# A change to a kernel

A Trainium2 kernel in raw Bass. Each change is traced through the code before it is run; then its result is given, and at the end why.

## The inputs

From the reference program:

~~~python
D_MODEL = 1024
BATCH = 1
SEQ = 1024
DEPTH = 2
DEC_BATCH = 8
DEC_SEQ = 1
PAST_LEN = 2048
PAGE_SIZE = 128
D_A = D_MODEL // 2
HEAD_A = 64
H_A = D_A // HEAD_A
W_LORA = 32
A_LORA = 64
G_LORA = 96
RWKV_COLS = 3 * D_A + W_LORA + A_LORA + G_LORA
D_B = D_MODEL - D_A
HEAD_B = 64
H_B = D_B // HEAD_B
KV_HEADS = 2
Q_PER_KV = H_B // KV_HEADS
SWA_COLS = D_B + 2 * KV_HEADS * HEAD_B
PROJ_COLS = RWKV_COLS + SWA_COLS
WINDOW = 128
N_BUCKETS = 32
MAX_EXACT = 16
REL_MAX_DIST = 128
POOL_WINDOWS = (2, 4, 8, 16)
N_POOL_GROUPS = len(POOL_WINDOWS)
POOL_GROUP = D_MODEL // N_POOL_GROUPS
POOL_KEEP = max(POOL_WINDOWS) - 1
N_EXPERTS = 16
N_GROUPS = 4
EXPERTS_PER_GROUP = N_EXPERTS // N_GROUPS
TOP_K = 2
D_FF = 256
N_EVEN = (DEPTH + 1) // 2
N_ODD = DEPTH // 2
ALPHA = (2.0 * DEPTH) ** 0.25
BETA = (8.0 * DEPTH) ** -0.25
LN_EPS = 1e-5
LNX_EPS = 64e-5
NEG_INF = -1e30
kernel_name = 'hybrid_rwkv7_swa_pool_moe_step'
~~~

The reference program's inputs, by name, type and shape:

~~~text
x_prompt: float32 [1, 1024, 1024]
x_sample: float32 [8, 1, 1024]
state_rwkv: float32 [1, 8, 8, 64, 64]
state_shift: float32 [1, 8, 1024]
cache_swa_k: float32 [1, 8, 128, 2, 64]
cache_swa_v: float32 [1, 8, 128, 2, 64]
state_pool: float32 [1, 8, 15, 1024]
w_in: float32 [1, 1024, 2496]
tshift_mu: float32 [1, 1728]
decay_w0: float32 [1, 512]
decay_w2: float32 [1, 32, 512]
iclr_a0: float32 [1, 512]
iclr_a2: float32 [1, 64, 512]
gate_w2: float32 [1, 96, 512]
k_k: float32 [1, 512]
k_a: float32 [1, 512]
r_k: float32 [1, 8, 64]
lnx_g: float32 [1, 512]
lnx_b: float32 [1, 512]
attn_sinks: float32 [1, 8]
rel_bias: float32 [32, 8]
w_out: float32 [1, 1024, 1024]
w_pool: float32 [1, 4, 256, 256]
pool_scale: float32 [1, 1024]
ln_mix_g: float32 [2, 1024]
ln_mix_b: float32 [2, 1024]
ln_ffn_g: float32 [2, 1024]
ln_ffn_b: float32 [2, 1024]
w_router: float32 [1024, 16]
b_router: float32 [16]
w_ex_gate: float32 [2, 16, 1024, 256]
w_ex_up: float32 [2, 16, 1024, 256]
w_ex_down: float32 [2, 16, 256, 1024]
~~~

## The kernel

This version passes the check below. Parts that the changes do not touch are left out, as marked.

~~~python
from contextlib import ExitStack
import math
import concourse.bass as bass
from concourse import mybir
import numpy as np
F32 = mybir.dt.float32
I32 = mybir.dt.int32
U32 = mybir.dt.uint32
ACT = mybir.ActivationFunctionType
ALU = mybir.AluOpType
AX = mybir.AxisListType.X
P = 128
D = 1024
KD = D // P
# ... lines 15 to 18 left out
TC = TT + NS
# ... lines 20 to 22 left out
HD = 64
# ... lines 24 to 40 left out
CH = 64
# ... lines 42 to 57 left out
class Linked:
    def __init__(self, eng, sem):
        self.eng, self.sem, self.n = eng, sem, 0
    def __call__(self, ins):
        ins.then_inc(self.sem, 1)
        self.n += 1
        self.eng.wait_ge(self.sem, self.n)
# ... lines 65 to 79 left out
    def sem(self, name):
        self.sems.append(self.nc.alloc_semaphore(f"{self.stage}_{name}"))
        return self.sems[-1]
# ... lines 83 to 86 left out
def project_attend(nc, io, pr, A, B, U, pq, vec, keep, const):
# ... lines 88 to 117 left out
    with Memory(nc, "pj") as m:
        xt = A[:, 0:3, 0:D]
        xT = m.sb("xT", [P, KD, 1 + TC])
        w = m.sb("w", [P, NW, KD, HW])
# ... lines 122 to 147 left out
        pb = m.psum("pb", [P, 8, 512])
        s_x = [m.sem(f"x{i}") for i in range(3)]
        s_w = [m.sem(f"w{i}") for i in range(NW)]
        s_id = m.sem("ident")
# ... lines 152 to 165 left out
        s_sq = m.sem("squares")
# ... lines 167 to 173 left out
        names = ("sink v_tr v_cp bias_rd sc masked neg ex inv prob_v prob_a ptr pcp o y out k0"
                 " k_in v_in s_in kt ktc qc ssc sscc tr mx sex spr tr2 tr2c so sy").split()
# ... lines 176 to 187 left out
        def of_block(at, first):
            n, step = divmod(at - first, 3)
            return (n, step) if 0 <= n < NT else (None, None)
        @block.sync
        def _(sp):
# ... lines 193 to 211 left out
            sp.dma_start(const["ident"][:, :], io["c_ident"]).then_inc(s_id, 16)
            for i in range(TILES):
                if i >= 3:
                    sp.wait_ge(s_tr, i - 2)
                if i < NT:
                    sp.dma_start(xt[:, i % 3, :], xp[P * i:P * i + P, :]).then_inc(s_x[i % 3], 16)
                else:
                    sp.dma_start(xt[0:NS, i % 3, :], io["x_sample"][:, 0, :]).then_inc(s_x[i % 3], 16)
                    sp.dma_start(xt[NS:2 * NS, i % 3, :], io["state_shift"][0]).then_inc(s_x[i % 3], 16)
# ... lines 221 to 265 left out
        def _(pe):
            ident = const["ident"]
            pe.wait_ge(s_id, 16)
            for i in range(TILES):
# ... lines 270 to 273 left out
                for k in range(KD):
                    b = pb[:, 2 * (i % 2) + k // 4, 128 * (k % 4):128 * (k % 4) + n]
                    last = nc.tensor.transpose(b, xt[0:n, i % 3, 128 * k:128 * k + 128], ident[0:n, 0:n])
# ... lines 277 to 401 left out
            for i, (k_slab, c0, mrows, tile) in enumerate(tiles):
                if i % 2 == 0:
                    pe.wait_ge(s_w[k_slab % NW], arrived[k_slab])
                for third, (_, _, _, tn) in enumerate(thirds):
# ... lines 406 to 416 left out
                    if tile == 13:
                        for k in range(KD // 2):
                            for half in range(2):
                                kk = KD // 2 * half + k
                                last = nc.tensor.matmul(product(at)[AL * half:AL * half + AL, 0:tn],
                                                        w[:, k_slab % NW, kk, c0:c0 + AL], xT[:, kk, x0:x0 + tn],
                                                        start=(k == 0), stop=(k == KD // 2 - 1))
                    for k in range(KD if tile != 13 else 0):
                        last = nc.tensor.matmul(product(at)[:, 0:tn], w[:, k_slab % NW, k, c0:c0 + mrows], xT[:, k, x0:x0 + tn],
                                                start=(k == 0), stop=(k == KD - 1))
# ... lines 427 to 436 left out
                    for c in range(2 * (at - NORMS), 2 * (at - NORMS) + 2):
                        if 0 <= c < 12:
                            pe.wait_ge(s_sq, c // 3 + 1)
                            pe.wait_ge(q["masked"], 4 * NT)
                            small_product(const["head_ones"][:, :], A[:, c // 3, :], c % 3)
# ... lines 442 to 453 left out
        def take_xT(eng, copy, par):
            for i in range(par, TILES, 2):
                n = P if i < NT else 2 * NS
                eng.wait_ge(s_tr, i + 1)
                src = pb[:, 2 * par:2 * par + 2, :].rearrange("p b (k t) -> p (b k) t", k=4)[:, :, 0:n]
                copy(xT[:, :, 1 + P * i:1 + P * i + n], src).then_inc(s_xT[par], 1)
        def copy_qkv(eng, copy, at):
            t0, _, n, _ = thirds[at % 3]
            eng.wait_ge(s_mm, at + 1)
            copy(pq[:, tiles[at // 3][3] - 14, 1 + t0:1 + t0 + n], product(at)[:, 1:1 + n]).then_inc(s_cp[at % 2], 1)
        @block.scalar
        def _(act):
            take_xT(act, nc.scalar.copy, 0)
# ... lines 467 to 493 left out
            def keys_out():
                act.wait_ge(q["v_tr"], 1)
                nc.scalar.copy(kv_out[:, 0, :], pb[:, 2, P:2 * P]).then_inc(q["k0"], 1)
                nc.scalar.copy(smp[:, 0, :], pb[0:NS, 2, 2 * P:3 * P]).then_inc(q["k0"], 1)
                nc.scalar.copy(smp[:, 1, :], pb[0:NS, 2, 0:P]).then_inc(q["k0"], 1)
                act.wait_ge(q["v_cp"], 1)
                nc.scalar.copy(kv_out[:, 1, :], vt[:, NT - 1, :]).then_inc(q["k0"], 1)
# ... lines 501 to 515 left out
            def probs(n, mm):
# ... lines 517 to 521 left out
                nc.scalar.copy(pT[:, 2 * mm:2 * mm + 2, j0:2, :], src[:, :, j0:2, :]).then_inc(q["pcp"], 1)
            def take_y(n):
                act.wait_ge(q["o"], n + 1)
                nc.scalar.copy(pq[:, 0:QPK, 1 + P * n:1 + P * n + P], pb[:, 6, :].rearrange("p (m t) -> p m t", m=QPK))\
                    .then_inc(q["y"], 1)
            def sample_keys(half):
                act.wait_ge(q["kt"], half + 1)
                nc.scalar.copy(kcT[:, 4 * half:4 * half + 4, :], pb[:, 7, :].rearrange("p (b k) -> p b k", b=4)).then_inc(q["ktc"], 1)
# ... lines 530 to 533 left out
            def sample_taken():
                act.wait_ge(q["so"], 2)
                for v in range(KVH):
                    own = slice(64 * v, 64 * v + 64)
                    last = nc.scalar.copy(pq[own, 0:QPK, S0C:S0C + NS].rearrange("p m b -> p b m"),
# ... lines 539 to 552 left out
            for i, (_, _, mrows, tile) in enumerate(tiles):
                for third, (t0, _, n, _) in enumerate(thirds):
# ... lines 555 to 557 left out
                    if i < PLAIN:
                        if at % 2 == 0:
                            copy_qkv(act, nc.scalar.copy, at)
# ... lines 561 to 564 left out
                    if at == 2:
                        act.wait_ge(s_bp, 1)
                        nc.scalar.copy(row, pb[0:H, 7, 0:VW]).then_inc(s_bc, 1)
# ... lines 568 to 734 left out
        def _(pool):
# ... lines 736 to 739 left out
            nc.gpsimd.memset(xT[:, :, 0:1], 0.0)
# ... lines 741 to 756 left out
def rwkv_chunks(nc, io, pr, A, B, U_, pq, w_swa, s_swa, const):
    HALF = CH // 2
    NLEV = 5
    with Memory(nc, "rc") as m:
# ... lines 761 to 766 left out
        first = m.sb("first_blocks", [P, 2, 4, 2, CH])
# ... lines 768 to 777 left out
        S = pq[:, 4:6, :].rearrange("p t s -> p (t s)")[:, 0:HR * HD].rearrange("p (i j) -> p i j", j=HD)
# ... lines 779 to 788 left out
        pb = m.psum("pb", [P, 8, 512])
        names = ("ex ft bke er erc vr vrc ab bka x0 xe0 xe0b lc rr rrc z zc x xe xt xc mv mvc as asc u uc"
                 " sd s sc y yc start so soc out"
                 " pre st rows_tr rows_cp rows_wr rows_rd step0 step1 ys yd ydr ytr").split()
        q = {k: m.sem(k) for k in names}
        block = m.block()
        ident = const["ident"]
# ... lines 796 to 828 left out
        def _(act):
# ... lines 830 to 837 left out
            def take_x(n, lev):
                act.wait_ge(q["xt"], NLEV * n + lev + 1)
                if lev == 0:
                    nc.scalar.copy(flat(X[:, :, :, :]), columns(0, 0, CH)).then_inc(q["xc"], 1)
                else:
                    nc.scalar.copy(halves_of(flat(X[:, :, :, :]), lev - 1, 0), halves_of(columns(0, 0, CH), lev - 1, 0))\
                        .then_inc(q["xc"], 1)
            def take_y(n):
                act.wait_ge(q["y"], n + 1)
                nc.scalar.copy(A[:, :, tile_cols(n)], pb[:, 3, :].rearrange("p (t s) -> p t s", t=4)).then_inc(q["yc"], 1)
            def take_end_rows(n, ch):
# ... lines 849 to 851 left out
                nc.scalar.copy(ends_r[:, ch, :], pb[:, 4 + ch, :]).then_inc(q["erc"], 1)
            def take_values(n):
                act.wait_ge(q["vr"], n + 1)
                for ch in range(2):
                    to = fr(1 - ch)
                    nc.scalar.copy(UV[to, n % 2, ch, :], pb[to, 3, :]).then_inc(q["vrc"], 1)
            def take_mv(n):
# ... lines 859 to 861 left out
                nc.scalar.copy(MV[:, :], pb[:, 3, :]).then_inc(q["mvc"], 1)
            def take_u(n, ch):
                own = fr(ch)
                act.wait_ge(q["u"], 2 * n + ch + 1)
                nc.scalar.copy(UV[own, n % 2, ch, :], pb[own, 2, :]).then_inc(q["uc"], 1)
            def take_sample_rows(j):
                act.wait_ge(q["rows_tr"], j + 1)
                nc.scalar.copy(vrow[j], pb[0:NS, 2, :]).then_inc(q["rows_cp"], 1)
# ... lines 870 to 906 left out
            nc.scalar.copy(So, pb[0:HD, 0, :].rearrange("p (h j) -> p h j", h=HA)).then_inc(q["soc"], 1)
            act.wait_ge(q["ytr"], 1)
            nc.scalar.copy(A[:, :, T:TT], pb[:, 1, 0:4 * NS].rearrange("p (t b) -> p t b", t=4))
        @block.gpsimd
        def _(pool):
# ... lines 912 to 924 left out
            def first_inverse(n):
# ... lines 926 to 930 left out
                tt(XT[own, n % 2, :, :, :].rearrange("p t a s -> p a t s"), first[own, :, :, 1, :],
                   const["eye"][own, :].unsqueeze(1).unsqueeze(1).to_broadcast([CH, 2, 4, CH]), ALU.add).then_inc(q["xe0b"], 1)
# ... lines 933 to 945 left out
        def _(pe):
# ... lines 947 to 980 left out
            def transposed(n, lev):
# ... lines 982 to 998 left out
                last.then_inc(q["xt"], 1)
# ... lines 1000 to 1042 left out
            def values(n):
                pe.wait_ge(q["vrc"], 2 * n + 2)
                for h in range(HA):
                    for ch in range(2):
                        o, hc = fr(1 - ch), slice(HD * h, HD * h + HD)
                        last = mm(pb[fr(ch), 3, hc], first[o, h % 2, h // 2, ch, :], UV[o, n % 2, ch, hc],
# ... lines 1049 to 1059 left out
            def inverse_applied(n, ch):
# ... lines 1061 to 1063 left out
                for h in range(HA):
                    hc = slice(HD * h, HD * h + HD)
                    last = mm(pb[own, 2, hc], XT[own, n % 2, h // 2, h % 2, :], MVAS[own, hc], start=True, stop=True)
# ... lines 1067 to 1076 left out
            def state_update(n, ch):
                pe.wait_ge(q["uc"], 2 * n + ch + 1)
                pe.wait_ge(q["erc"], 2 * n + 2)
                for t in range(4):
                    for par in range(2):
                        hc = hcol(par, t)
                        last = mm(pb[fr(par), 2, HD * t:HD * t + HD], ends_r[:, ch, hc:hc + HD],
                                  UV[:, n % 2, ch, hc:hc + HD], start=True, stop=True)
                last.then_inc(q["s"], 1)
            def output(n):
                for t in range(4):
                    for ch in range(2):
                        for par in range(2):
                            hc, at = hcol(par, t), P * t + CH * ch
                            last = mm(pb[fr(par), 3, at:at + CH], UV[:, n % 2, ch, hc:hc + HD], RT[:, n % 2, par, t, ch, :],
# ... lines 1092 to 1176 left out
        def _(dve):
            tt = nc.vector.tensor_tensor
            def eight(name):
                w = const[name].shape[-1]
                return const[name][:, :].unsqueeze(1).to_broadcast([P, 8, w])
            def take_b_k_by_a(n):
# ... lines 1183 to 1186 left out
                tt(first[:, :, :, :, :].rearrange("p a t c s -> p (a t) (c s)"),
                   pb[:, 4:6, :].rearrange("p a (t s) -> p (a t) s", t=4), eight("first"), ALU.mult).then_inc(q["x0"], 1)
            def first_inverse(n):
# ... lines 1190 to 1193 left out
                tt(XT[own, n % 2, :, :, :].rearrange("p t a s -> p a t s"), first[own, :, :, 0, :],
                   const["eye"][own, :].unsqueeze(1).unsqueeze(1).to_broadcast([CH, 2, 4, CH]), ALU.add).then_inc(q["xe0"], 1)
# ... lines 1196 to 1202 left out
            def take_z(n, lev):
                dve.wait_ge(q["z"], NLEV * n + lev + 1)
                both = columns(6, 0, HALF).unsqueeze(2).to_broadcast([P, 8, 2, HALF])
                of_head = const[f"lev{lev + 1}T"][:, :].rearrange("p (a b) -> p a b", a=2)
# ... lines 1207 to 1336 left out
def router_columns(pe, bank, wr, xT, n):
    for k in range(KD):
        g = k % RG
        last = pe.matmul(bank[RW * g:RW * g + RW, 0:n], wr[:, k, :], xT[:, k, 0:n], start=(k < RG), stop=(k + RG >= KD))
    return last
def group_sums(pool, eng, sel, ident, sem):
    eng.tensor_tensor(sel[:, :], ident[0:RG * RW, 0:E], ident[0:RG * RW, RW:RW + E], ALU.add).then_inc(sem, 1)
    pool.wait_ge(sem, 1)
    eng.tensor_tensor(sel[:, :], sel[:, :], ident[0:RG * RW, 2 * RW:2 * RW + E], ALU.add).then_inc(sem, 1)
class PoolMixInputs:
    def __init__(self, nc, io, m, late):
        self.sem = m.sem("pool_mix_inputs")
        self.g_ffn, self.b_ffn, self.g_mix, self.b_mix = [late[:, i, :] for i in range(4)]
        self.w, self.scale = m.sb("w_pool", [P, KD, 256]), m.sb("pool_scale", [P, D])
        self.wr = m.sb("w_router", [P, KD, RW])
        self.hist = m.sb("history", [NS * KEEP, D])
        self.band, self.first = m.sb("band", [P, 4, P]), m.sb("band_first", [P, 4, P])
        self.before = m.sb("band_before", [P, 4, 16])
# ... lines 1355 to 1363 left out
        for t, name in ((self.band, "band"), (self.first, "band_first"), (self.before, "band_before"),
# ... lines 1365 to 1367 left out
def combine_pool_mix(nc, io, xr, gates, slots, lg, pm, s_stored, const):
    ORDER = [NT] + list(range(NT))
    with Memory(nc, "cm") as m:
        r = m.sb("expert_rows", [P, TILES, 2, D])
        feats = m.sb("pooled", [P, 2, KD, P])
        xT = m.sb("xT", [P, KD, P])
# ... lines 1374 to 1379 left out
        pb = m.psum("pb", [P, 8, 512])
        LN = "res st var root rs g x".split()
        qa = {k: m.sem(f"a_{k}") for k in LN}
        qb = {k: m.sem(f"b_{k}") for k in LN}
        q = {k: m.sem(k) for k in "eps alpha sel first wscaled band feats tr cp rp rpc rl ev zero keep".split()}
# ... lines 1385 to 1392 left out
        def _(pool):
# ... lines 1394 to 1403 left out
            nc.gpsimd.tensor_scalar(alpha_i[:, :], const["ident"][:, :], ALPHA, None, ALU.mult).then_inc(q["alpha"], 1)
            group_sums(pool, nc.gpsimd, sel, const["ident"], q["sel"])
# ... lines 1406 to 1419 left out
        def _(pe):
            mm = nc.tensor.matmul
            pe.wait_ge(pm.sem, pm.all)
            def band(j):
# ... lines 1424 to 1427 left out
                for k in range(KD):
# ... lines 1429 to 1433 left out
                    elif i == 0:
                        last = mm(o, xr[:, 0, f], pm.first[:, gi, :], start=True, stop=True)
# ... lines 1436 to 1454 left out
            def transposes(j):
# ... lines 1456 to 1460 left out
                for k in range(KD):
                    last = nc.tensor.transpose(pb[:, 4 + k // 4, P * (k % 4):P * (k % 4) + n], xr[0:n, i, P * k:P * k + P],
                                               const["ident"][0:n, 0:n])
                last.then_inc(q["tr"], 1)
            def router(j):
# ... lines 1466 to 1468 left out
                router_columns(nc.tensor, pb[:, 6, :], pm.wr, xT, rows(ORDER[j])).then_inc(q["rp"], 1)
# ... lines 1470 to 1489 left out
        def _(act):
            act.wait_ge(q["eps"], 1)
            def first_gate(j):
# ... lines 1493 to 1495 left out
                nc.scalar.activation(r[0:n, i, 0, :], r[0:n, i, 0, :], ACT.Identity,
                                     scale=gates[0:n, i, 0:1]).then_inc(q["first"], 1)
            def copy_x(j):
                n = rows(ORDER[j])
                act.wait_ge(q["tr"], j + 1)
                if j:
                    act.wait_ge(q["rp"], j)
                nc.scalar.copy(xT[:, :, 0:n], pb[:, 4:6, :].rearrange("p b (k t) -> p (b k) t", k=4)[:, :, 0:n])\
                    .then_inc(q["cp"], 1)
            def copy_feats(j):
# ... lines 1506 to 1509 left out
                nc.scalar.copy(feats[:, j % 2, :, 0:n], pb[:, 0:2, :].rearrange("p b (k t) -> p (b k) t", k=4)[:, :, 0:n])\
                    .then_inc(q["feats"], 1)
            def copy_parts(j):
# ... lines 1513 to 1516 left out
                nc.scalar.copy(part[:, 0:n], pb[0:RG * RW, 6, 0:n]).then_inc(q["rpc"], 1)
            first_gate(0)
            for s in steps:
                if live(s - 3):
                    copy_x(s - 3)
# ... lines 1522 to 1532 left out
        def _(dve):
# ... lines 1534 to 1540 left out
            def gather_residual(j):
# ... lines 1542 to 1544 left out
                dve.wait_ge(q["first"], j + 1)
# ... lines 1546 to 1574 left out
        last = nc.vector.bn_stats(s[0:n, 6 * h:6 * h + 6], src[:, 512 * h:512 * h + 512])
# ... lines 1576 to 1595 left out
def mix_out(nc, io, pr, ya, pq, vec, w_swa, s_swa, xr, lg, s_stored, tables, const):
    LAG = 2
    SWA, RWKV = (4, 5, 6, 7), (0, 1, 2, 3)
    with Memory(nc, "mo0") as m:
        w = m.sb("w", [P, 4, D])
        g2 = m.sb("gate_w2", [GL, DA])
        wr = m.sb("w_router", [P, KD, RW])
# ... lines 1603 to 1607 left out
        xT = m.sb("xT", [P, KD, P])
        sq = m.sb("squares", [P, 4, P])
# ... lines 1610 to 1615 left out
        pb = m.psum("pb", [P, 8, 512])
        q = {k: m.sem(k) for k in ("in g2 w_rwkv0 w_rwkv1 mm res st var root rs g x tr cp sel rp rpc rl ev eps zero"
                                   " mu d sq vy sd rkk rk bo bv gt gc chain rd yd pick cg cgc").split()}
# ... lines 1619 to 1646 left out
        def _(pool):
# ... lines 1648 to 1656 left out
            nc.gpsimd.memset(const["lnx_eps"][:, :], LNX_EPS).then_inc(q["eps"], 1)
# ... lines 1658 to 1665 left out
            group_sums(pool, nc.gpsimd, sel, const["ident"], q["sel"])
            pool.wait_ge(q["sel"], 2)
            nc.gpsimd.memset(lg[:, NT, :], 0.0).then_inc(q["zero"], 1)
            ident = const["ident"]
# ... lines 1670 to 1677 left out
        def _(pe):
            mm = nc.tensor.matmul
            ones = const["head_ones"][:, :]
# ... lines 1681 to 1735 left out
            def transpose_x(i):
                n = rows(i)
                pe.wait_ge(q["x"], i + 1)
                if i:
                    pe.wait_ge(q["cp"], i)
                for k in range(KD):
                    last = nc.tensor.transpose(pb[:, 4 + k // 4, P * (k % 4):P * (k % 4) + n], xr[0:n, i, P * k:P * k + P],
                                               const["ident"][0:n, 0:n])
                last.then_inc(q["tr"], 1)
            def router(i):
# ... lines 1746 to 1751 left out
                router_columns(nc.tensor, pb[:, 6, :], wr, xT, rows(i)).then_inc(q["rp"], 1)
# ... lines 1753 to 1803 left out
        def _(act):
# ... lines 1805 to 1811 left out
            def deviations(j):
                act.wait_ge(q["vy"], j + 1)
                nc.scalar.activation(sq[:, :, 0:rows(j)], bank(j), ACT.Sqrt, scale=1.0 / HD, bias=const["lnx_eps"][:, :])\
                    .then_inc(q["sd"], 1)
            def copy_gates(j):
# ... lines 1817 to 1819 left out
                nc.scalar.copy(gate[:, :, 0:rows(j)], bank(j)).then_inc(q["gc"], 1)
            def copy_x(i):
                n = rows(i)
                act.wait_ge(q["tr"], i + 1)
                if i:
                    act.wait_ge(q["rp"], i)
                nc.scalar.copy(xT[:, :, 0:n], pb[:, 4:6, :].rearrange("p b (k t) -> p (b k) t", k=4)[:, :, 0:n])\
                    .then_inc(q["cp"], 1)
            def copy_parts(i):
# ... lines 1829 to 1832 left out
                nc.scalar.copy(part[:, 0:n], pb[0:RG * RW, 6, 0:n]).then_inc(q["rpc"], 1)
# ... lines 1834 to 1836 left out
            for i in range(TILES + LAG):
                if i >= LAG:
                    copy_x(i - LAG)
# ... lines 1840 to 1846 left out
                if i == NT:
                    act.wait_ge(q["cg"], 1)
                    act.wait_ge(q["res"], NT)
                    nc.scalar.copy(groups, pb[:, 0:2, :].rearrange("p b n -> p (b n)")).then_inc(q["cgc"], 1)
# ... lines 1851 to 1910 left out
        self.sem = m.sem("tables")
# ... lines 1912 to 1916 left out
def load_gate_up(sp, io, layer, e, u, weights):
    wgu, wd, s_w = weights
    for k in range(0, KD, KD // 2):
        sp.dma_start(wgu[:, u, k:k + KD // 2, :],
                     io["w_ex_gate_up"][layer][bass.ds(e, 1), :, k:k + KD // 2, :].rearrange("a p k f -> p (a k) f"))\
            .then_inc(s_w[u], 16)
def load_down(sp, io, layer, e, u, weights):
    wgu, wd, s_w = weights
    sp.dma_start(wd[:, u, :, :], io["w_ex_down_by_row"][layer][bass.ds(e, 1)].rearrange("a p k n -> p (a k) n"))\
        .then_inc(s_w[u], 16)
def keep_busy(nc, bank, ident, times):
    for _ in range(times):
        nc.tensor.matmul(bank[:, 0:P], ident[:, :], ident[:, :], start=True, stop=True)
def experts(nc, io, layer, xr, lg, gates, slots, table, weights, tables, stored, const, ahead, s_ahead):
    with Memory(nc, f"ex{layer}") as m:
        wgu, wd, s_w = weights
        p = m.sb("probs", [P, TILES, E])
        w16 = m.sb("work", [P, TILES, E])
        best = m.sb("best", [P, 2, TILES, E])
        A = m.sb("assigned", [P, TILES, E])
        slot = m.sb("slot", [P, TILES, E])
        upto = m.sb("counts_upto", [P, E, TILES])
        t9 = m.sb("per_token", [P, 8, TILES])
        gs = m.sb("group", [P, 6, TILES, NG])
        nb = m.sb("blocks_per_expert", [P, 4, E])
        tf = m.sb("table_f", [P, T_LEN])
        token = m.sb("token_of_slot", [P, NBLK + 1], U32)
        now = m.sb("tokens_now", [P, 3], U32)
        lane_u = m.sb("lane_of_slot", [P, TILES, 2], U32)
        padded = m.sb("padded_counts", [P, E], U32)
        group_sum = m.sb("group_sum", [RG * RW, RW])
        t = tables.t
        s_stored, n_stored = stored
        rows_ax = m.sb("x_rows", [P, 4, D])
        xs, ax = rows_ax[:, 0:2, :], rows_ax[:, 2:4, :]
        xT = m.sb("xT", [P, KD, P])
        h = m.sb("hidden", [P, 2, FF])
        hT = m.sb("hiddenT", [P, 2, P])
        y = m.sb("y_rows", [P, D])
        x_last = xT[:, :, :].rearrange("p k t -> p (k t)")
        lists = rows_ax[:, 1:4, :].rearrange("p u d -> p (u d)")
        at_lane = [lists[:, TILES * P * c:TILES * P * (c + 1)].rearrange("p (t l) -> p t l", t=TILES) for c in range(2)]
        in_block = lists[:, 2 * TILES * P:2 * TILES * (P + RW)].rearrange("p (c t b) -> p c t b", c=2, t=TILES)
        part = hT[0:RG * RW, 0, :]
        cmpb = y[:, 0:T_ENDS * E].rearrange("p (b e) -> p b e", e=E)
        half_wgu = xr[:, 0:4, :].rearrange("p r d -> p (r d)").rearrange("p (k n) -> p k n", k=KD)
# ... lines 1963 to 1969 stand in the diff
        block = m.block()
        least = -(-2 * TT // P)
        N3 = [P, TILES, E]
        def per_token(a):
            return a.unsqueeze(2).to_broadcast(N3)
        def entry(eng, at, low, high):
            return eng.value_load(table[0:1, bass.ds(at, 1)], min_val=low, max_val=high)
        def steps(eng, body):
            last = entry(eng, T_LAST, least - 1, NBLK - 1)
            for u in range(2):
                body(0, u, True)
            with eng.Fori(1, (least - 1) // 2) as i:
                for u in range(2):
                    body(i, u, False)
            with eng.Fori((least - 1) // 4, NBLK // 4) as c:
                with eng.If(4 * c <= last):
                    body(2 * c, 0, False)
                    with eng.If(4 * c + 1 <= last):
                        body(2 * c, 1, False)
                        with eng.If(4 * c + 2 <= last):
                            body(2 * c + 1, 0, False)
                            with eng.If(4 * c + 3 <= last):
                                body(2 * c + 1, 1, False)
            return last
        @block.sync
        def _(sp):
            def load(e, u):
                end_plus_1 = entry(sp, T_ENDS + e - SETS, 2, 2 * NBLK + 1)
                sp.wait_ge(q["gu"], end_plus_1 // 2)
                load_gate_up(sp, io, layer, e, u, weights)
                sp.wait_ge(q["halves_plus_1"], end_plus_1)
                load_down(sp, io, layer, e, u, weights)
            def arrived(i, u):
                sp.wait_ge(s_w[u], 48 * i + 48)
                sp.sem_inc(q["loaded"], 1)
            for u in range(EARLY):
                load_gate_up(sp, io, layer, u, u, weights)
                load_down(sp, io, layer, u, u, weights)
            for u in range(EARLY):
                arrived(0, u)
            sp.wait_ge(s_xs[0], 16)
            for u in range(EARLY, SETS):
                load_gate_up(sp, io, layer, u, u, weights)
                load_down(sp, io, layer, u, u, weights)
            for u in range(EARLY, SETS):
                arrived(0, u)
            sp.wait_ge(r["tab"], 1)
            with sp.Fori(1, E // SETS) as i:
                for u in range(SETS):
                    load(SETS * i + u, u)
                    arrived(i, u)
            for dst, src in ahead:
                sp.dma_start(dst, src).then_inc(s_ahead, 16)
        @block.gpsimd
        def _(pool):
            def load_rows(j, u):
                nc.gpsimd.tensor_copy(now[:, u:u + 1], token[:, bass.ds(j, 1)]).then_inc(r["now"], 1)
                pool.wait_ge(r["now"], j + 1)
                pool.sem_inc(r["tokens_set"], 1)
                pool.indirect_dma_start(xs[:, u, :], None, io["x_stored"],
                                        bass.IndirectOffsetOnAxis(ap=now[:, u:u + 1], axis=0)).then_inc(s_xs[u], 16)
            def body(i, u, first):
                j = 2 * i + u
                if not (first and u == 0):
                    pool.wait_ge(q["xt"], j)
                    pool.wait_ge(q["alpha_x"], j)
                load_rows(j + 1, 1 - u)
            ident = const["ident"]
            nc.gpsimd.tensor_tensor(group_sum[:, :], ident[0:RG * RW, 0:RW], ident[0:RG * RW, RW:2 * RW], ALU.add).then_inc(r["sum"], 1)
            pool.wait_ge(r["sum"], 1)
            nc.gpsimd.tensor_tensor(group_sum[:, :], group_sum[:, :], ident[0:RG * RW, 2 * RW:3 * RW], ALU.add).then_inc(r["sum"], 1)
            pool.wait_ge(r["token_list"], 1)
            pool.wait_ge(s_stored, n_stored)
            load_rows(0, 0)
            pool.wait_ge(r["tab"], 1)
            last = steps(pool, body)
            pool.wait_ge(q["xca"], last + 2)
            pool.wait_ge(q["xcv"], last + 2)
            nc.gpsimd.tensor_copy(now[:, 2:3], token[:, bass.ds(last, 1)]).then_inc(r["now"], 1)
            pool.wait_ge(r["now"], last + 3)
            pool.sem_inc(r["tokens_set"], 1)
            pool.indirect_dma_start(x_last, None, io["x_stored"],
                                    bass.IndirectOffsetOnAxis(ap=now[:, 2:3], axis=0)).then_inc(s_last, 16)
        @block.tensor
        def _(pe):
            mm = nc.tensor.matmul
            def transpose_x(i, u):
                pe.wait_ge(s_xs[u], 16 * i + 16)
# ... lines 2058 to 2063 stand in the diff
                pe.wait_ge(q["b_down"], j + 1)
                pe.wait_ge(q["hc"], j + 1)
                for half in range(2):
                    cols = slice(512 * half, 512 * half + 512)
                    for k in range(2):
                        a = mm(pb[0:HALF, 5 + half, :], hT[:, k, 0:HALF], w[:, k, cols], start=(k == 0), stop=(k == 1))
                        b = mm(pb[HALF:P, 5 + half, :], hT[:, k, HALF:P], half_wd[:, k, cols], start=(k == 0), stop=(k == 1))
                a.then_inc(q["halves_plus_1"], 1)
                b.then_inc(q["halves_plus_1"], 1)
            def body(i, u, first):
                j = 2 * i + u
# ... lines 2075 to 2096 stand in the diff
                for k in range(2):
                    last = nc.tensor.transpose(pb[:, 4, P * k:P * k + P], h[:, u, P * k:P * k + P], const["ident"][:, :])
                last.then_inc(q["ht"], 1)
            a = A[:, :, :].rearrange("p t e -> p (t e)")
            pe.wait_ge(tables.sem, tables.all)
            keep_busy(nc, pb[:, 1, :], const["ident"], 28)
            pe.wait_ge(r["as"], 1)
            mm(pb[:, 5, 0:TILES * E], t["ones"][:, :], A[:, :, :].rearrange("p t e -> p e t"), start=True, stop=True)
            mm(pb[:, 6, 0:TILES * E], t["not_earlier"][:, :], a, start=True, stop=True).then_inc(r["rk"], 1)
            keep_busy(nc, pb[:, 1, :], const["ident"], 28)
            pe.wait_ge(r["blocks"], 1)
            for c in range(2):
                pe.wait_ge(r["lanes"], c + 1)
                for i in range(TILES):
                    j = TILES * c + i
                    g = RW * (j % RG)
                    last = mm(pb[g:g + RW, 7, 0:P], in_block[:, c, i, :], at_lane[c][:, i, :],
                              start=(j < RG), stop=(j + RG >= 2 * TILES))
            last.then_inc(r["parts"], 1)
            pe.wait_ge(r["sum"], 2)
            pe.wait_ge(r["part"], 1)
            mm(pb[:, 4, 0:NBLK], part, group_sum[:, 0:NBLK], start=True, stop=True).then_inc(r["tokens"], 1)
            keep_busy(nc, pb[:, 2, :], const["ident"], 24)
            transpose_x(0, 0)
            pe.wait_ge(r["tab"], 1)
            pe.sem_inc(q["halves_plus_1"], 1)
            final = steps(pe, body)
# ... lines 2124 to 2132 stand in the diff
                act.wait_ge(q["y"], j + 1)
                act.dma_start(io["slots_out"][bass.ds(j * P, P), :], y[:, :]).then_inc(s_st, 16)
            def second_half(j, first, expert):
                act.wait_ge(q["loaded"], expert + 1)
                if not first:
                    act.wait_ge(q["halves_plus_1"], 2 * j + 1)
                src = wd[:, bass.ds(expert % SETS, 1), :, :].rearrange("p c k n -> p (c k n)")
                nc.scalar.copy(half_wd.rearrange("p k n -> p (k n)"), src).then_inc(q["b_down"], 1)
            def body(i, u, first):
                j = 2 * i + u
                expert = entry(act, T_HALVES + j, 0, E - 1)
                act.wait_ge(s_xs[u], 16 * i + 16)
                if not first:
                    act.wait_ge(q["y"], j - 1)
                nc.scalar.activation(ax[:, u, :], xs[:, u, :], ACT.Identity, scale=ALPHA).then_inc(q["alpha_x"], 1)
                act.wait_ge(q["gu"], j + 1)
# ... lines 2149 to 2155 stand in the diff
                if not (first and u == 0):
                    out(j - 1)
            act.wait_ge(r["mx"], 1)
            nc.scalar.activation(p[:, :, :], p[:, :, :], ACT.Exp).then_inc(r["ex"], 1)
            act.wait_ge(r["parts"], 1)
            nc.scalar.copy(part, pb[0:RG * RW, 7, 0:P]).then_inc(r["part"], 1)
            act.wait_ge(r["tab"], 1)
            expert = entry(act, T_HALVES, 0, E - 1)
            act.wait_ge(s_stored, n_stored)
# ... lines 2165 to 2171 stand in the diff
            act.sem_inc(q["stored"], 1)
        @block.vector
        def _(dve):
            link = Linked(dve, r["chain"])
            tt, ts, red = nc.vector.tensor_tensor, nc.vector.tensor_scalar, nc.vector.tensor_reduce
            dve.wait_ge(tables.sem, tables.all)
            link(tt(p[:, :, :], lg[:, :, :], t["b_router"][:, :].unsqueeze(1).to_broadcast(N3), ALU.add))
            link(red(t9[:, 0, :], p[:, :, :], AX, ALU.max))
            tt(p[:, :, :], p[:, :, :], per_token(t9[:, 0, :]), ALU.subtract).then_inc(r["mx"], 1)
            dve.wait_ge(r["ex"], 1)
            pv = p[:, :, :].rearrange("p t (g e) -> p t g e", g=NG)
            e0, e1, e2, e3 = (pv[:, :, :, k] for k in range(EPG))
            tt(gs[:, 0], e0, e1, ALU.max)
            tt(gs[:, 1], e0, e1, ALU.min)
            tt(gs[:, 2], e2, e3, ALU.max)
            link(tt(gs[:, 3], e2, e3, ALU.min))
            tt(gs[:, 4], gs[:, 0], gs[:, 2], ALU.max)
            tt(gs[:, 5], gs[:, 0], gs[:, 2], ALU.min)
            link(tt(gs[:, 1], gs[:, 1], gs[:, 3], ALU.max))
            link(tt(gs[:, 5], gs[:, 5], gs[:, 1], ALU.max))
            link(tt(gs[:, 4], gs[:, 4], gs[:, 5], ALU.add))
            link(red(t9[:, 0, :], gs[:, 4], AX, ALU.max))
            G3 = [P, TILES, NG]
            link(tt(gs[:, 0], gs[:, 4], t9[:, 0, :].unsqueeze(2).to_broadcast(G3), ALU.is_equal))
            link(tt(gs[:, 0], gs[:, 0], t["rank_g"][:, :].unsqueeze(1).to_broadcast(G3), ALU.mult))
            link(red(t9[:, 0, :], gs[:, 0], AX, ALU.max))
            link(tt(gs[:, 0], gs[:, 0], t9[:, 0, :].unsqueeze(2).to_broadcast(G3), ALU.is_equal))
            G4 = [P, TILES, NG, EPG]
            tt(pv, pv, gs[:, 0].unsqueeze(3).to_broadcast(G4), ALU.mult)
            link(ts(gs[:, 1], gs[:, 0], -1.0, None, ALU.add))
            link(tt(pv, pv, gs[:, 1].unsqueeze(3).to_broadcast(G4), ALU.add))
            for c in range(2):
                link(red(t9[:, 1 + c, :], p[:, :, :], AX, ALU.max))
                link(tt(w16[:, :, :], p[:, :, :], per_token(t9[:, 1 + c, :]), ALU.is_equal))
                link(tt(w16[:, :, :], w16[:, :, :], t["rank_e"][:, :].unsqueeze(1).to_broadcast(N3), ALU.mult))
                link(red(t9[:, 0, :], w16[:, :, :], AX, ALU.max))
                link(tt(best[:, c], w16[:, :, :], per_token(t9[:, 0, :]), ALU.is_equal))
                if c == 0:
                    link(nc.vector.scalar_tensor_tensor(out=p[:, :, :], in0=best[:, 0], scalar=-4.0, in1=p[:, :, :],
                                                        op0=ALU.mult, op1=ALU.add))
            link(tt(A[:, :, :], best[:, 0], best[:, 1], ALU.add))
            tt(A[:, :, :], A[:, :, :], per_token(t["valid"][:, :]), ALU.mult).then_inc(r["as"], 1)
            link(tt(t9[:, 3, :], t9[:, 1, :], t9[:, 2, :], ALU.add))
# ... lines 2215 to 2241 left out
                    t9[:, 0:2, :].unsqueeze(3).to_broadcast(B4), ALU.is_equal))
            tt(in_block[:, :, :, :], in_block[:, :, :, :],
               t["token"][:, :].rearrange("p (c t) -> p c t", c=2).unsqueeze(3).to_broadcast(B4), ALU.mult).then_inc(r["blocks"], 1)
            L3 = [P, TILES, P]
            for c in range(2):
                tt(at_lane[c], t["lane"][:, :].unsqueeze(1).to_broadcast(L3), t9[:, 6 + c, :].unsqueeze(2).to_broadcast(L3),
                   ALU.is_equal).then_inc(r["lanes"], 1)
            dve.wait_ge(r["tokens"], 1)
            nc.vector.memset(token[:, NBLK:NBLK + 1], 0)
            nc.vector.tensor_copy(token[:, 0:NBLK], pb[:, 4, 0:NBLK]).then_inc(r["token_list"], 1)
            B3 = [P, T_HALVES, E]
            link(ts(nb[:, 3, :], nb[:, 2, :], -float(HALF), None, ALU.add))
            for s in range(2):
                last = tt(cmpb[:, s * T_HALVES:(s + 1) * T_HALVES, :], t["block_first"][:, 0:T_HALVES].unsqueeze(2).to_broadcast(B3),
                          nb[:, 2 + s, :].unsqueeze(1).to_broadcast(B3), ALU.is_ge)
            link(last)
            link(red(tf[:, 0:T_ENDS], cmpb[:, :, :], AX, ALU.add))
            link(ts(tf[:, 0:T_ENDS], tf[:, 0:T_ENDS], float(E - 1), None, ALU.min))
            ts(tf[:, T_ENDS:T_ENDS + E], nb[:, 2, :], 1.0 / HALF, 1.0, ALU.mult, ALU.add)
            used = cmpb[:, 0:2, :].rearrange("p b e -> p (b e)")[:, 0:NBLK]
            link(ts(used, t["block_first"][:, 0:NBLK], nb[:, 2, E - 1:E], None, ALU.is_lt))
            link(red(tf[:, T_LAST:T_LAST + 1], used, AX, ALU.add))
            link(ts(tf[:, T_LAST:T_LAST + 1], tf[:, T_LAST:T_LAST + 1], -1.0, None, ALU.add))
            nc.vector.tensor_copy(table[:, :], tf[0:1, :]).then_inc(r["tab"], 1)
            dve.wait_ge(r["tab"], 1)
            def out(i, u, first):
                j = 2 * i + u
                dve.wait_ge(q["halves_plus_1"], 2 * j + 3)
                dve.wait_ge(q["alpha_x"], j + 1)
                if not (first and u == 0):
                    dve.wait_ge(s_st, 16 * j)
                nc.vector.tensor_tensor(y[:, :], ax[:, u, :], pb[:, 5:7, :].rearrange("p b n -> p (b n)"), ALU.add)\
                    .then_inc(q["y"], 1)
            def second_half(j, expert, part):
                src = wgu[:, bass.ds(expert % SETS, 1), 4 * part:4 * part + 4, :].rearrange("p c k n -> p (c k n)")
                nc.vector.tensor_copy(half_wgu[:, 4 * part:4 * part + 4, :].rearrange("p k n -> p (k n)"), src)\
                    .then_inc(q["b_gate_up"], 1)
            def body(i, u, first):
                j = 2 * i + u
                expert = entry(dve, T_HALVES + j + 1, 0, E - 1)
                dve.wait_ge(q["loaded"], expert + 1)
                dve.wait_ge(q["b_read"], j + 1)
# ... lines 2284 to 2299 stand in the diff
            dve.wait_ge(s_st, 16 * final)
            nc.vector.scalar_tensor_tensor(out=y[:, :], in0=x_last, scalar=ALPHA,
                                           in1=pb[:, 5:7, :].rearrange("p b n -> p (b n)"), op0=ALU.mult, op1=ALU.add)\
                .then_inc(q["y"], 1)
def combine(nc, io, xr, gates, slots, ln, const):
    g, b, s_ln = ln
    with Memory(nc, "cb1") as m:
        r = m.sb("expert_rows", [P, TILES, 2, D])
        diag = m.sb("gate_diagonals", [P, 2, 2, P])
        st = m.sb("stats", [P, 2, 18])
        eps = m.sb("eps", [P, 1])
        pb = m.psum("pb", [P, 8, 512])
        q = {k: m.sem(k) for k in "eps diag res st var root rs g x out".split()}
        s_r = [m.sem(f"rows{i}") for i in range(TILES)]
        block = m.block()
        def x_(i):
            return xr[0:rows(i), i, :]
        def summed(i):
            return pb[0:rows(i), 2 * (i % 4):2 * (i % 4) + 2, :].rearrange("p b n -> p (b n)")
        @block.gpsimd
        def _(pool):
            nc.gpsimd.memset(eps[:, :], LN_EPS).then_inc(q["eps"], 1)
            for i in range(TILES):
                n = rows(i)
                for c in range(2):
                    pool.indirect_dma_start(r[0:n, i, c, :], None, io["slots_out"],
                                            bass.IndirectOffsetOnAxis(ap=slots[0:n, i, c:c + 1], axis=0))\
                        .then_inc(s_r[i], 16)
        @block.sync
        def _(sp):
            for i in range(TILES):
                sp.wait_ge(q["x"], i + 1)
                dst = io["o_y_prompt"][0, P * i:P * i + P, :] if i < NT else io["o_y_sample"][:, 0, :]
                sp.dma_start(dst, x_(i)).then_inc(q["out"], 16)
            sp.wait_ge(q["out"], 16 * TILES)
        @block.tensor
        def _(pe):
            for i in range(TILES):
                n = rows(i)
                if i >= 4:
                    pe.wait_ge(q["g"], i - 3)
                out = pb[:, 2 * (i % 4):2 * (i % 4) + 2, :]
# ... lines 2342 to 2350 left out
        def _(act):
            def diagonals(i):
# ... lines 2353 to 2355 left out
                for c in range(2):
                    nc.scalar.activation(diag[0:n, i % 2, c, :], const["ident"][0:n, :], ACT.Identity,
# ... lines 2358 to 2372 left out
def constants():
# ... lines 2374 to 2385 left out
    tabs["first"] = np.block([[chunk["lev0T"], chunk["up"]], [chunk["up"], chunk["lev0T"]]])
# ... lines 2387 to 2400 left out
    first = inside / np.minimum(w, i[None, None, :] + 1) - now
    before = (i[:, None, None] - P > np.arange(16)[None, None, :] - w) / w
# ... lines 2403 to 2406 left out
    out = {**{k: v for k, v in tabs.items()}, "onehot": onehot, "neg": np.full((1, 8), NEG), "own": own,
           "rowhead": np.tile(np.eye(8), (NS, 1)),
           "band": flat(band), "band_first": flat(first), "band_before": flat(before), "band_history": flat(of_hist / w),
# ... lines 2410 to 2427 left out
def build(nc, io):
    with ExitStack() as whole:
        sb = lambda ctx, name, shape, dt=F32: ctx.enter_context(nc.sbuf_tensor(name, shape, dt))
        const = {"ident": sb(whole, "k_ident", [P, P])}
# ... lines 2432 to 2439 left out
        with ExitStack() as layer0:
            mix_const = {k: sb(layer0, f"k_{k}", [P, P if k in SQUARE else CH]) for k in SQUARE + CHUNK}
            mix_const.update({k: sb(layer0, f"k_{k}", [P, CH]) for k in LEVELS})
            mix_const["first"] = sb(layer0, "k_first", [P, 2 * CH])
            const.update(mix_const)
            const["lnx_eps"] = sb(layer0, "lnx_eps", [P, 1])
# ... lines 2446 to 2459 left out
            with ExitStack() as rwkv:
                pr = sb(rwkv, "mixed", [P, 14, TT])
                with ExitStack() as recurrence:
                    B = sb(recurrence, "kk_rate", [P, 4, TT])
                    U = sb(recurrence, "decay_sums", [P, 4, UW])
                    project_attend(nc, io, pr, ya, B, U, pq, vec, loads, const)
                    late = whole.enter_context(nc.sbuf_tensor("late_rows", [P, 4, D], F32, side="right"))
                    rwkv_chunks(nc, io, pr, ya, B, U, pq, late, s_swa, const)
                xr = whole.enter_context(nc.sbuf_tensor("x_rows", [P, TILES, D], F32, side="right"))
                mix_out(nc, io, pr, ya, pq, vec, late, s_swa, xr, lg, s_stored[0], tables, const)
        def moe(layer, ahead, s_ahead):
            with Memory(nc, f"ew{layer}") as m:
                weights = (m.sb("w_gate_up", [P, SETS, KD, 2 * FF]), m.sb("w_down", [P, SETS, 2, D]),
                           [m.sem(f"weights{u}") for u in range(SETS)])
                experts(nc, io, layer, xr, lg, gates, slots, table, weights, tables, (s_stored[layer], 16 * TILES), const, ahead, s_ahead)
        with Memory(nc, "pm") as m:
            pm = PoolMixInputs(nc, io, m, late)
            moe(0, pm.loads, pm.sem)
            combine_pool_mix(nc, io, xr, gates, slots, lg, pm, s_stored[1], const)
        with Memory(nc, "fl") as m:
            g, b, s_ln = late[:, 0, :], late[:, 1, :], m.sem("ln")
            moe(1, [(t, io[f"ln_ffn_{k}"][1:2, :].to_broadcast([P, D])) for k, t in (("g", g), ("b", b))], s_ln)
            combine(nc, io, xr, gates, slots, (g, b, s_ln), const)
# ... lines 2483 to 2510 left out
~~~

## The check

Each version is built for the chip and then run in the instruction-level simulator with its race detector on. The run must end, and the outputs must be finite and agree with the reference within bounds. A version can fail by a data race, a semaphore race, a deadlock, NaN or inf, wrong values, a read of memory that it has not written, or a refusal by the build. The simulator fills memory that was never written with NaN and refuses most reads of bytes that still belong to an earlier tile.

## Change 1, to the kernel above

~~~diff
--- before.py
+++ after.py
@@ -1963,7 +1963,7 @@
         half_wd = xr[:, 4:6, :]
         pb = m.psum("pb", [P, 8, 512])
         r = {k: m.sem(f"route_{k}") for k in "mx ex as rk chain lanes blocks sum parts part tokens token_list now tokens_set tab".split()}
-        q = {k: m.sem(k) for k in "gu xt halves_plus_1 ht silu h xca xcv hc alpha_x y b_read b_gate_up b_down loaded stored".split()}
+        q = {k: m.sem(k) for k in "gu xt_first xt halves_plus_1 ht silu h xca xcv hc alpha_x y b_read b_gate_up b_down loaded stored".split()}
         s_xs = [m.sem(f"x_rows{u}") for u in range(2)]
         s_st = m.sem("y_rows_stored")
         s_last = m.sem("x_rows_of_last_landed")
@@ -2058,6 +2058,8 @@
                 for k in range(KD):
                     last = nc.tensor.transpose(pb[:, k // 4, P * (k % 4):P * (k % 4) + P], xs[:, u, P * k:P * k + P],
                                             const["ident"][:, :])
+                    if k == 1:
+                        last.then_inc(q["xt_first"], 1)
                 last.then_inc(q["xt"], 1)
             def down(j, c):
                 w = wd[:, bass.ds(c, 1), :, :].rearrange("p c k n -> p (c k) n")
@@ -2075,22 +2077,25 @@
                 c = entry(pe, j, 0, E - 1) % SETS
                 w = wgu[:, bass.ds(c, 1), :, :].rearrange("p c k n -> p (c k) n")
                 pe.wait_ge(q["xca"], j + 1)
-                pe.wait_ge(q["xcv"], j + 1)
-                pe.wait_ge(q["b_gate_up"], 2 * j + 2)
+                pe.wait_ge(q["b_gate_up"], 2 if first and u == 0 else 2 * j + 1)
                 if not first:
                     pe.wait_ge(q["h"], j - 1)
                 for k in range(KD):
+                    if k == 2:
+                        pe.wait_ge(q["xcv"], j + 1)
+                    if k == 4 and not (first and u == 0):
+                        pe.wait_ge(q["b_gate_up"], 2 * j + 2)
                     mm(pb[0:HALF, 2 + u, :], xT[:, k, 0:HALF], w[:, k, :], start=(k == 0), stop=(k == KD - 1))
                     last = mm(pb[HALF:P, 2 + u, :], xT[:, k, HALF:P], half_wgu[:, k, :], start=(k == 0), stop=(k == KD - 1))
                     if k == 3:
                         last.then_inc(q["b_read"], 1)
                 last.then_inc(q["gu"], 1)
-                transpose_x(i + u, 1 - u)
                 if not (first and u == 0):
                     c_before = entry(pe, j - 1, 0, E - 1) % SETS
                     if not first:
                         pe.wait_ge(q["y"], j - 1)
                     down(j - 1, c_before)
+                transpose_x(i + u, 1 - u)
                 pe.wait_ge(q["h"], j + 1)
                 if not (first and u == 0):
                     pe.wait_ge(q["hc"], j)
@@ -2124,9 +2129,10 @@
             c = entry(pe, final, 0, E - 1) % SETS
             pe.wait_ge(q["y"], final)
             down(final, c)
-        def copy_x(eng, copy, half, sem, j):
-            eng.wait_ge(q["xt"], j + 1)
-            copy(xT[:, 4 * half:4 * half + 4, :], pb[:, half, :].rearrange("p (k t) -> p k t", k=4)).then_inc(q[sem], 1)
+        def copy_x(eng, copy, squares, transposed, copied, j):
+            a, z = squares
+            eng.wait_ge(q[transposed], j + 1)
+            copy(xT[:, a:z, :], pb[:, 0:2, :].rearrange("p b (k t) -> p (b k) t", k=4)[:, a:z, :]).then_inc(q[copied], 1)
         @block.scalar
         def _(act):
             def out(j):
@@ -2149,7 +2155,7 @@
                 if not first:
                     act.wait_ge(q["ht"], j - 1)
                 nc.scalar.activation(h[:, u, :], pb[:, 2 + u, 0:FF], ACT.Silu).then_inc(q["silu"], 1)
-                copy_x(act, nc.scalar.copy, 0, "xca", j + 1)
+                copy_x(act, nc.scalar.copy, (0, 2), "xt_first", "xca", j + 1)
                 second_half(j, first and u == 0, expert)
                 act.wait_ge(q["ht"], j + 1)
                 nc.scalar.copy(hT[:, :, :], pb[:, 4, 0:2 * P].rearrange("p (k t) -> p k t", k=2)).then_inc(q["hc"], 1)
@@ -2165,7 +2171,7 @@
             act.wait_ge(q["loaded"], expert + 1)
             nc.scalar.copy(half_wgu[:, 0:4, :].rearrange("p k n -> p (k n)"),
                            wgu[:, bass.ds(expert % SETS, 1), 0:4, :].rearrange("p c k n -> p (c k n)")).then_inc(q["b_gate_up"], 1)
-            copy_x(act, nc.scalar.copy, 0, "xca", 0)
+            copy_x(act, nc.scalar.copy, (0, 2), "xt_first", "xca", 0)
             last = steps(act, body)
             out(last)
             act.wait_ge(s_st, 16 * last + 16)
@@ -2284,16 +2290,16 @@
                 second_half(j + 1, expert, 0)
                 dve.wait_ge(q["silu"], j + 1)
                 nc.vector.tensor_tensor(h[:, u, :], h[:, u, :], pb[:, 2 + u, FF:2 * FF], ALU.mult).then_inc(q["h"], 1)
-                copy_x(dve, nc.vector.tensor_copy, 1, "xcv", j + 1)
                 dve.wait_ge(q["gu"], j + 1)
                 second_half(j + 1, expert, 1)
+                copy_x(dve, nc.vector.tensor_copy, (2, KD), "xt", "xcv", j + 1)
                 if not (first and u == 0):
                     out(i - 1 + u, 1 - u, first)
             expert = entry(dve, T_HALVES, 0, E - 1)
             dve.wait_ge(s_stored, n_stored)
             dve.wait_ge(q["loaded"], expert + 1)
             second_half(0, expert, 1)
-            copy_x(dve, nc.vector.tensor_copy, 1, "xcv", 0)
+            copy_x(dve, nc.vector.tensor_copy, (2, KD), "xt", "xcv", 0)
             final = steps(dve, body)
             dve.wait_ge(q["halves_plus_1"], 2 * final + 3)
             dve.wait_ge(s_last, 16)
~~~

### Trace

1. The hunks, in order.
 - Semaphore list: adds `xt_first`.
 - `transpose_x`: the transpose with `k == 1` increments `xt_first`; the `k == 7` one still increments `xt`. PSUM banks 0 and 1.
 - PE `body`: the `xcv` wait moves to `k == 2`. The `b_gate_up` wait is split into `2j + 1` at the top (2 for block 0) and `2j + 2` at `k == 4`. `transpose_x(i + u, 1 - u)` moves below `down(j - 1, ...)`.
 - `copy_x`: takes a range of squares, reads banks 0 and 1 as eight squares, and has separate wait and increment names.
 - ACT body and ACT prologue: squares 0 and 1, waiting on `xt_first`, incrementing `xca`.
 - DVE body and DVE prologue: squares 2 to 7, waiting on `xt`, incrementing `xcv`. In the body the copy moves after the `gu` wait and `second_half(j + 1, expert, 1)`.

2. Counts of `xt_first`. Each `transpose_x` gives one increment, all from PE. The prologue call makes 1 and body j's call makes j+2. ACT waits 1 in the prologue and `j + 2` in body j (`copy_x(..., j + 1)` waits on its argument plus one). For j=0 that is 2, for j=5 it is 7, and at the final block it is final+2. The name is in the list, so `q["xt_first"]` exists. The counts agree.

3. Shapes. `pb[:, 0:2, :].rearrange("p b (k t) -> p (b k) t", k=4)[:, a:z, :]` gives `[128, 2, 128]` for (0, 2) and `[128, 6, 128]` for (2, 8). The destinations `xT[:, 0:2, :]` and `xT[:, 2:8, :]` match. Together they cover eight squares without overlap, so every square of `xT` is written. ACT and DVE may both read PSUM and write SBUF, and the elements are 4 bytes wide. Nothing is illegal here.

4. Does any matmul read `xT` before it is copied? k=0 and k=1 read squares 0 and 1, behind `pe.wait_ge(q["xca"], j + 1)`. k=2 and later are behind `pe.wait_ge(q["xcv"], j + 1)`. In the other direction, ACT overwrites squares 0 and 1 in body j after `act.wait_ge(q["gu"], j + 1)`, and DVE overwrites 2 to 7 after `dve.wait_ge(q["gu"], j + 1)`. `gu` is incremented by the k=7 matmul, and the Trainium skill's TensorE page states that matmuls start and complete in program order, so all reads of block j are done. This closes.

5. `b_gate_up`. Block 0 gets one increment from ACT and one from DVE, in either order; PE waits for 2 before k=0, which needs both. Each DVE body adds part 0 and then part 1. For j=1 the waits are 3 (part 0 of block 1 in) and 4 at k=4 (part 1). For j=5 they are 11 and 12. Value 11 means both block-0 parts, eight for blocks 1 to 4, and part 0 of block 5. The condition `k == 4 and not (first and u == 0)` skips only block 0, already served. Part 1 is rewritten only after `gu`, part 0 after `b_read`. This closes.

6. Does moving `transpose_x` below `down` make a cycle? In body j, `down(j - 1)` waits on `b_down >= j`, `hc >= j` and, when not first, `y >= j - 1`.
 - `b_down` and `hc` at j come from ACT body j-1, whose own waits include `xt_first >= j + 1` and `ht >= j`; both come from PE body j-1.
 - `y >= j - 1` comes from DVE's `out` of block j-2, in DVE body j-1. That sits behind `xt >= j + 1` (PE body j-1) and `halves_plus_1 >= 2(j-2) + 3 = 2j - 1`, which `down(j - 2)` in PE body j-1 reaches.
 
 With j=2: `y >= 1` needs DVE body 1, which needs `xt >= 3`... checked again: body 1 copies block 2, `copy_x(..., 2)` waits `xt >= 3`. The general value is thus j+1 = 3, given by the prologue, PE body 0 and PE body 1. All are earlier than PE body 2. Body 0 has no `down`, so the start does not block either. For the last body the transposed block final+1 has rows loaded by Pool's `load_rows(j + 1, 1 - u)`, which waits `xt >= j`, already met. No cycle.

7. After the loop Pool writes `x_last` over `xT` behind `xca >= last + 2` and `xcv >= last + 2`. Both copies of the extra block increment those, and both follow `gu` of the last block. This closes.

8. Are banks 0 and 1 rewritten while still being read? `transpose_x` in PE body j follows that body's waits `xca >= j + 1` and `xcv >= j + 1`, so both copies of block j have finished. This closes.

9. What do the engines do on bank 0 between `xt_first` and `xt`? The transposes write `pb[:, k // 4, P * (k % 4):...]`, so k=0 to 3 all fall in bank 0, on all 128 partitions. The increment rides on k=1. ACT's `eng.wait_ge(q[transposed], j + 1)` is then met and it reads columns 0 to 255 of bank 0, while PE still has k=2 and k=3 to write at columns 256 to 511 of the same bank. In the prologue, `transpose_x(0, 0)` issues k=2 and k=3 with no wait after k=1. In every body the same holds. No semaphore orders those two writes with ACT's read. In the original, ACT waited on `xt`, after all eight.

10. Do the disjoint columns make this safe? The Trainium skill's PSUM page says no: a TensorE write and a ScalarE read in the same bank and 32-partition quadrant at one time raise a collision whether the bytes are the same or disjoint, and the hardware does not arbitrate. Guarding must go by bank and quadrant. Here all four quadrants coincide.

11. A second pair: DVE now reads squares 2 and 3, columns 256 to 511 of bank 0, after `xt`. ACT's read of squares 0 and 1 waits only on `xt_first`, and DVE does not wait on `xca` before its copy. In the prologue both copies can run together. The same page counts a ScalarE read against a VectorE read as a collision. Formerly the halves were bank 0 for ACT and bank 1 for DVE, so the readers never met.

12. Weighing. Counts, shapes, reuse of `xT` and the wait graph hold. The unordered sharing of bank 0, PE writing k=2 and k=3 against ACT's copy of squares 0 and 1, exists from the first block on every schedule; the ACT and DVE reads of bank 0 are a later and less certain pair. The bytes do not overlap, so a detector by bytes alone would miss both, but a check that includes bank conflicts should stop at the first. The forecast is a race in the form of a PSUM bank conflict.

Verdict before the run: it fails with a data race (chance of passing: 14 in 100).

### Result

The version failed with a data race.

~~~text
PsumBankConflict: PSUM bank conflict (core 0): Activation READ(ex0_pb) and the earlier PE WRITE(ex0_pb) both use PSUM bank 0, partitions 0-31, and nothing orders them: the earlier instruction is PE instruction #4249 and engine Activation is only synchronized with PE instructions through #4247.
Prior Instruction I-8131 :  PE Matmult out=[dt.float32@ex0_pb_set+384:[[4096, 128], [1, 128]]] in=[dt.float32@k_ident_set:[[128, 128], [1, 128]], dt.float32@ex0_x_rows_set+384:[[4096, 128], [1, 128]]] start_tensor_calc=True stop_tensor_calc=True is_transpose=True tile_size=(128, 128) tile_position=(0, 0) 
Current Instruction I-9452 : ACT TensorCopy wait:S[ex0_xt_first]>=1 out=[dt.float32@ex0_xT_set:[[1024, 128], [1, 256]]] in=[dt.float32@ex0_pb_set:[[4096, 128], [1, 256]]]  update:S[ex0_xca]++1
~~~

## Trying a fix

Step 9 found it: PE #4249 is the k=3 transpose into `ex0_pb_set+384`, while I-9452 waits only for `ex0_xt_first` at 1, carried by #4247, k=1. Step 11 names the second bank 0 pair. The repair signals after k=3 and splits the copies by bank: squares 0 to 3 for ACT, 4 to 7 for DVE.

~~~diff
--- before.py
+++ after.py
@@ -2059,5 +2059,5 @@
                     last = nc.tensor.transpose(pb[:, k // 4, P * (k % 4):P * (k % 4) + P], xs[:, u, P * k:P * k + P],
                                             const["ident"][:, :])
-                    if k == 1:
+                    if k == 3:
                         last.then_inc(q["xt_first"], 1)
                 last.then_inc(q["xt"], 1)
@@ -2082,5 +2082,5 @@
                     pe.wait_ge(q["h"], j - 1)
                 for k in range(KD):
-                    if k == 2:
+                    if k == 4:
                         pe.wait_ge(q["xcv"], j + 1)
                     if k == 4 and not (first and u == 0):
@@ -2156,5 +2156,5 @@
                     act.wait_ge(q["ht"], j - 1)
                 nc.scalar.activation(h[:, u, :], pb[:, 2 + u, 0:FF], ACT.Silu).then_inc(q["silu"], 1)
-                copy_x(act, nc.scalar.copy, (0, 2), "xt_first", "xca", j + 1)
+                copy_x(act, nc.scalar.copy, (0, 4), "xt_first", "xca", j + 1)
                 second_half(j, first and u == 0, expert)
                 act.wait_ge(q["ht"], j + 1)
@@ -2172,5 +2172,5 @@
             nc.scalar.copy(half_wgu[:, 0:4, :].rearrange("p k n -> p (k n)"),
                            wgu[:, bass.ds(expert % SETS, 1), 0:4, :].rearrange("p c k n -> p (c k n)")).then_inc(q["b_gate_up"], 1)
-            copy_x(act, nc.scalar.copy, (0, 2), "xt_first", "xca", 0)
+            copy_x(act, nc.scalar.copy, (0, 4), "xt_first", "xca", 0)
             last = steps(act, body)
             out(last)
@@ -2293,5 +2293,5 @@
                 dve.wait_ge(q["gu"], j + 1)
                 second_half(j + 1, expert, 1)
-                copy_x(dve, nc.vector.tensor_copy, (2, KD), "xt", "xcv", j + 1)
+                copy_x(dve, nc.vector.tensor_copy, (4, KD), "xt", "xcv", j + 1)
                 if not (first and u == 0):
                     out(i - 1 + u, 1 - u, first)
@@ -2300,5 +2300,5 @@
             dve.wait_ge(q["loaded"], expert + 1)
             second_half(0, expert, 1)
-            copy_x(dve, nc.vector.tensor_copy, (2, KD), "xt", "xcv", 0)
+            copy_x(dve, nc.vector.tensor_copy, (4, KD), "xt", "xcv", 0)
             final = steps(dve, body)
             dve.wait_ge(q["halves_plus_1"], 2 * final + 3)
~~~

After `xt_first` PE writes only bank 1, ACT reads only bank 0, and DVE reads bank 1 after `xt`. Matmuls 0 to 3 wait for `xca`, 4 to 7 also for `xcv`; the next transposes follow both. All counts stay as they were. The remaining risk is a fault hidden behind the first, in the moved `down` or the split `b_gate_up` wait; both close on recount, so a pass is likely. Chance of passing: 90 in 100.

The patched version passed the check.

The run confirms that signalling after k=3 and splitting the copies at the bank border removes the reported conflict; it tests neither the moved `transpose_x` nor the split `b_gate_up` wait alone, and the patched version was not run on a chip. The patch cures the fault. It gives up the start after two transposes: `xca` now covers four squares. Keeping the k=1 signal would need its two squares in a bank that neither the later transposes nor DVE's copy use, or waits that order those accesses with ACT's copy.

## Why change 1 failed

The rule that decides is order by bank and quadrant, not by bytes; the Trainium skill's PSUM page states it. In the passing kernel ACT and DVE both waited on `xt`, after k=7, and read a bank each.

A chip can be harmed: the PSUM page measured TensorE writes against ScalarE reads in one bank and quadrant raising `PSUM_COLLISION` even at disjoint columns, with readers mostly getting wrong data. Whether these two overlap in time was not run.

The trace in hindsight. Step 9 decided it, and step 10 supplied the bank rule. The message names one of the two writes that step 9 gave, in the prologue instance it described. Recounted: `xt_first` reaches j+2 after body j, `b_gate_up` 11 is 2+8+1, and `y >= 1` at j=2 rests on `xt >= 3`.

The pass settles for the simulator step 6's question of a cycle, since the patched version keeps `transpose_x` below `down`, and the split waits of step 5. The second pair, ACT and DVE reading bank 0 in step 11, is absent from the patched version, where ACT reads bank 0 and DVE bank 1; no run reported it.

To carry over. When a semaphore is moved to an earlier write of a PSUM group so that a reader can start sooner, check which bank the remaining writes use: disjoint columns of one bank and quadrant still conflict, so those writes must go to another bank or quadrant, or be ordered with the read.
